# A change to a kernel

A Trainium2 kernel in raw Bass. Each change is traced through the code before it is run; then its result is given, and at the end why.

## The inputs

From the reference program:

~~~python
D_MODEL = 1024
BATCH = 1
SEQ = 512
DEPTH = 2
GRID_W = 64
CTX_LEN = 256
EXPAND = 2
D_INNER = EXPAND * D_MODEL
HG_HEAD_DIM = 128
HG_HEADS = D_INNER // HG_HEAD_DIM
HG_STREAMS = 5
FT_GROUPS = 8
FT_GROUP_DIM = D_INNER // FT_GROUPS
CHUNK = 64
N_MIXERS = 2
N_HGRN = (DEPTH + 1) // 2
N_FOURIER = DEPTH // 2
EPS = 1e-6
DEPTH_2 = 1
N_META = 16
D_RNN = 1024
N_RNN_HEADS = 4
RNN_HEAD_DIM = D_RNN // N_RNN_HEADS
RNN_CONV_WIDTH = 4
RG_LRU_C = 8.0
D_CONV = 1024
CONV_WIDTH = 31
D_FF = 2816
FFN_RESIDUAL_WEIGHT = 0.5
IN_SIZES = (D_RNN, D_RNN, D_CONV, D_CONV, D_MODEL, D_MODEL)
IN_TOTAL = sum(IN_SIZES)
IN_SPLITS = tuple(int(v) for v in np.cumsum(IN_SIZES)[:-1])
_drawn_inputs = setup_inputs
def setup_inputs(seed=0):
    out = dict(first_inputs(seed))
    for name, value in second_inputs(seed + 1).items():
        if name != "x":
            out[name + "_2"] = value
    return out
def setup_inputs(seed=0):
    import zlib
    import numpy as np
    out = dict(_drawn_inputs(seed))
    spreads = {}
    factors = {'ctx': 7.924,
     'c_ctx': 8.0,
     'ada_b': 4.779,
     'norm_g': 3.14,
     'hg_lb_logits': 6.511,
     'hg_norm_g': 4.358,
     'ffn1_norm_2': 6.461,
     'mix_norm_2': 6.388,
     'b_in_2': 9.824,
     'rnn_conv_b_2': 12.127,
     'rg_b_a_2': 61.123,
     'rg_b_x_2': 49.451,
     'conv_dw_b_2': 64.0,
     'conv_ln_g_2': 61.368,
     'conv_ln_b_2': 200.0,
     'conv_b_proj_2': 200.0,
     'ffn2_norm_2': 21.987,
     'final_norm_2': 21.067}
    for name, (base, spread) in spreads.items():
        noise = np.random.default_rng([zlib.crc32(name.encode()), seed]).standard_normal(out[name].shape)
        drawn = base * np.exp(spread * noise) if base else spread * noise
        out[name] = __import__('jax').numpy.asarray(drawn.astype(out[name].dtype))
    for name, factor in factors.items():
        out[name] = (out[name] * factor).astype(out[name].dtype)
    return out
~~~

## The kernel

This version passes the check below. Parts that the changes do not touch are left out, as marked.

~~~python
from contextlib import ExitStack
import numpy as np
import concourse.bass as bass
from concourse import mybir
F32 = mybir.dt.float32
F32R = mybir.dt.float32r
I32 = mybir.dt.int32
ALU = mybir.AluOpType
ACT = mybir.ActivationFunctionType
ds = bass.ds
P = 128
D = 1024
KD = D // P
E = 2048
HEADS = E // P
T = 512
TT = T // P
TC = 256
CT = TC // P
TA = TC + T
AT = TA // P
GROUPS = 8
META = 16
TM = META + T
HALF = TM // 2
# ... lines 26 to 32 left out
EARLY = 4
# ... lines 34 to 37 left out
LATE = 2
# ... lines 39 to 41 left out
BF = 258
HALF_T = T // 2
FOLD = TT // 2
# ... lines 45 to 62 left out
        self.eng, self.sem, self.base, self.i, self.per, self.n = eng, sem, 0, 0, 0, 0
# ... lines 64 to 66 left out
    def wait(self, lag=0):
        self.eng.wait_ge(self.sem, self.i * self.per + self.base + self.n - lag)
    def link(self, instruction):
        self.mark(instruction)
        self.wait()
# ... lines 72 to 80 left out
        self.nc, self.at, self.start = nc, start, start
    def take(self, name, shape, dt=F32):
        size = int(np.prod(shape[1:])) * 4
        tensor = self.nc.alloc_sbuf_tensor_at(name, shape, dt, offset=self.at)
        self.at += (size + 31) // 32 * 32
        return tensor
# ... lines 87 to 99 left out
def halves(ap):
    return ap.rearrange("p (a b) -> p a b", a=2)
def program(nc, wts, ada_in, gate_in, x_in, ctx_in, meta_in, vec_in, mask_in, ident_in, dft_in, chan_in, out):
    nblocks = wts.shape[0]
    with ExitStack() as top:
        def sem(name):
            return top.enter_context(nc.semaphore(name))
# ... lines 107 to 111 left out
        ones_d = g.take("ones_d", [P, P])
        ones_h = g.take("ones_h", [P, P])
        ident = g.take("ident", [P, P])
        eps = g.take("eps", [P, 1])
# ... lines 116 to 121 stand in the diff
        gates = g.take("gates", [P, 16, 2])
        scale = g.take("scale", [P, 3, KD])
# ... lines 124 to 163 left out
        x1 = f.take("x1", [P, KD, T])
        n1 = {k: f.take(f"n1_{k}", [P, 2 if k == "tmp" else 1, T]) for k in ("sum", "sq", "tmp")}
# ... lines 166 to 179 left out
        h_now, h_fold = f.take("h_now", [P, T]), f.take("h_fold", [P, T])
# ... lines 181 to 186 left out
        hb = b.take("hb", [P, KD, TM])
        n2 = {k: b.take(f"n2_{k}", [P, 2 if k == "tmp" else 1, TM]) for k in ("sum", "sq", "tmp")}
        n_hi, n_lo = b.take("n_hi", [P, KD, TM], F32R), b.take("n_lo", [P, KD, TM], F32R)
# ... lines 190 to 206 left out
        pp, odd_taps = mk.take("pp", [P, 2, TM]), n2["tmp"][:, 1, 0:T]
        m = m.over()
        mg_hi, mg_lo = m.take("mg_hi", [P, KD, T], F32R), m.take("mg_lo", [P, KD, T], F32R)
        mt, centred_sq = m.take("mt", [P, 2, T]), m.take("centred_sq", [P, KD, T])
        m = b.over()
        fin = m.take("fin", [P, KD, T])
        ps = top.enter_context(nc.psum_tensor("ps", [P, 8, T], F32))
# ... lines 214 to 239 left out
        def residual_sems(tag):
            return {k: sem(f"{tag}_{k}") for k in ("res", "sq", "add")}
# ... lines 242 to 249 stand in the diff
        h_folded, z_out, cos_done = sem("h_folded"), sem("z_out"), sem("cos_done")
        p_hi_done, p_split = sem("p_hi_done"), sem("p_split")
# ... lines 252 to 254 left out
        for f_ in ("f1", "f2"):
            sems = {k: sem(f"{f_}_{k}") for k in ("scaled", "gate", "up", "product", "hi", "lo")}
            ffn |= {f"{f_}{c}": (sems, n_ * 8) for n_, c in enumerate("abc")}
# ... lines 258 to 260 left out
        ln_pe, ln_act, ln_dve, ln_sum = sem("ln_pe"), sem("ln_act"), sem("ln_dve"), sem("ln_sum")
        ln_norm, ln_silu, ln_hi, ln_lo = [sem(f"ln_{n}") for n in ("norm", "silu", "hi", "lo")]
# ... lines 263 to 265 left out
        nf_hi, nf_lo = y_lo[:, 0:KD], y_lo[:, KD:2 * KD]
        def col(name, j, n=1):
            return vec[:, ds(VEC[name] + j, n)]
        def row(t, j):
            return t[:, j] if isinstance(j, int) else t[:, ds(j, 1)].rearrange("p a n -> p (a n)")
        def tree(l):
            if l == 0:
                return f_st[:]
            at = TA - (TA >> (l - 1))
            return f_tree[:, :, at:at + (TA >> l)]
        def siblings(l):
# ... lines 277 to 282 stand in the diff
            def __init__(self):
# ... lines 284 to 332 left out
        def _(pool):
# ... lines 334 to 358 left out
            pool.dma_start(x1[:], x_in).then_inc(x1_in_s, 16)
            pool.wait_ge(y_cut, HEADS)
            pool.dma_start(F_raw[:], dft_in[:, 0:FOLD]).then_inc(dft_in_s, 16)
# ... lines 362 to 365 left out
        def _(pe):
# ... lines 367 to 373 left out
            def take(k):
                s, use = st.slot(k)
                pe.wait_ge(lo_ready[s], use + 2)
                return s
            def tiles(s, outs, xs, ks, start, stop, first=0):
                for n, k in enumerate(ks):
                    c = slice((first + n) * P, (first + n + 1) * P)
                    last = three(outs, w_hi[:, s, c], w_lo[:, s, c], *xs(k),
                                 start=start and n == 0, stop=stop and n == len(ks) - 1)
                return last
# ... lines 384 to 390 left out
            def mean(N, n, src, added=None, bank=6):
                if added:
                    pe.wait_ge(added["add"], KD + 1)
                else:
                    pe.wait_ge(N["sum"], 1)
                if n == TM:
                    for q in range(2):
                        last = nc.tensor.matmul(ps[:, 6 + q, 0:HALF], ones_d[:], src[:, q * HALF:(q + 1) * HALF],
                                                start=True, stop=True)
# ... lines 400 to 405 stand in the diff
            pe.sem_inc(w_used[1], 1)
# ... lines 407 to 409 left out
            for n, (raw_, a, b_) in enumerate(ADA_LOADS):
# ... lines 411 to 425 left out
            pe.wait_ge(N0C["root"], 1)
            def tile(t):
                return slice(t * P, (t + 1) * P)
            def as_cut(N, xs, earlier=0):
                def of(k):
                    pe.wait_ge(N["lo"], k + 1 + earlier)
                    return xs(k)
                return of
            def pe_head(i, j):
# ... lines 435 to 437 left out
                def begin_output():
                    k, n = next(parts)
                    xs = as_cut({"lo": y_cut}, whole(y_hi, y_lo))
# ... lines 441 to 444 left out
                    at, half = k // EARLY * KD, (KD - (LATE if k >= EARLY else 0)) // 2
# ... lines 446 to 449 left out
                def project(k, part):
# ... lines 451 to 454 left out
                    if part == "a":
                        s = take(k)
                        free(k)
                        xs = whole(h_hi, h_lo)
                        tiles(s, [ps[:, a]], as_cut(N0, xs) if j is None and k == 0 else xs, range(4), True, False)
                    elif part == "b":
                        xs = whole(h_hi, h_lo)
# ... lines 462 to 465 left out
                    elif part == "c":
                        xs = whole(hc_hi, hc_lo, 0, TC)
# ... lines 468 to 590 left out
            for i in range((KD - EARLY) // 2):
                st.enter(0, 4)
                for a in range(2):
                    for q in range(2):
                        s = take(a * 2 + q)
                        if q == 0:
                            pe.wait_ge(RC["res"], (3, 5, 7, 8)[i * 2 + a])
# ... lines 598 to 604 stand in the diff
                tiles(s, [ps[:, k]], whole(nf_hi, nf_lo), range(KD), True, True).then_inc(w_used[s], 1)
            def turn(c):
                pe.wait_ge(h_folded, c + 1)
                for t in range(TT):
                    last = nc.tensor.transpose(ps[:, 4, tile(t)], h_fold[:, tile(t)], ident[:])
                last.then_inc(pe_ft, 1)
            def over_tokens(c):
                pe.wait_ge(dft_split["dve"], 1)
                pe.wait_ge(dve_ft, c * 2 + 2)
                for t in range(TT):
                    part, m_ = divmod(t, FOLD)
                    o, at = ((ps[:, 6, 0:BF], slice(0, BF)), (ps[:, 7, 0:HALF_T], slice(HALF_T, T)))[part]
# ... lines 617 to 620 left out
            xs, second = as_cut(N1, whole(nf_hi, nf_lo)), KD // 2
# ... lines 622 to 649 left out
            def pe_group(i, j):
# ... lines 651 to 675 left out
                def begin_output(k):
# ... lines 677 to 681 left out
                    tiles(s, [ps[:, k]], whole(y_hi, y_lo), range(KD), True, False).then_inc(w_used[s], 1)
# ... lines 683 to 699 left out
            for k in range(EARLY):
                s = take(k)
                tiles(s, [ps[:, k]], last_y, range(KD, 2 * KD), False, True).then_inc(w_used[s], 1)
            st.leave(1)
            residual(RF, (KD - EARLY) // 2, 2, whole(y_hi, y_lo), T, done=EARLY)
# ... lines 705 to 712 stand in the diff
            def last_rows(R, N, done, h_, n, count):
                st.enter(0, 2)
                s = []
                for half in range(2):
                    xs = half_of(*h_, half, n)
                    for a in range(2):
# ... lines 719 to 725 stand in the diff
                st.leave(1)
            def feed_forward(tags, before_, N, last_tag, n, x_, h_, late_mean, N_next):
# ... lines 728 to 731 left out
                def first(k):
# ... lines 733 to 735 left out
                def one(S, i, before, xs):
                    st.enter(i, 2)
                    for k, reader in ((0, "scaled"), (1, "up")):
# ... lines 739 to 742 left out
                        tiles(s, o, inner if k else xs, range(KD), True, True).then_inc(w_used[s], 1)
                before_R = before_
                for tag, count in zip(tags, FF_GROUPS):
                    S, before = ffn[tag]
                    early = 0 if before else 1
                    if early:
                        one(S, 0, 0, first)
                        if halves_:
                            pe.wait_ge(RF["add"], KD + 1)
                            nc.tensor.matmul(ps[:, 4], ones_d[:], n1["sum"][:, 0], start=True, stop=True
                                             ).then_inc(NFIN["mean"], 1)
# ... lines 754 to 758 left out
                    pe.wait_ge(S["scaled"], before + count + 1)
                    if tag in half_done:
                        residual(R, KD // 2 - 1, 1, as_cut(S, hs, before + 1), n, count)
                        last_rows(R, N_next, half_done[tag], h_, n, count)
                        continue
                    residual(R, KD // 2, 1, as_cut(S, hs, before + 1), n, count)
                    pe.wait_ge(R["res"], KD + (2 if tag == tags[-1] else 1))
# ... lines 766 to 772 stand in the diff
                    s = take(k)
                    if k in WIDE:
                        p_ = WIDE.index(k)
                        pe.wait_ge(mx_acc, i * 14 + 3 + (WIDE[p_ - 2] if p_ > 1 else WIDE[p_ - 2] - 14))
                        xs = halved(n_hi, n_lo) if k < 6 else whole(n_hi, n_lo, META, TM)
                        o = bank2(2 * (p_ % 2)) if k < 6 else [ps[:, 2 * (p_ % 2)]]
                        tiles(s, o, xs if k else as_cut(NMIX, xs), range(KD), True, True).then_inc(w_used[s], 1)
# ... lines 780 to 784 left out
                    for m_ in range(2):
                        last = tiles(s, bank2(4 + 2 * m_), halved(xr_hi, xr_lo), range(2), True, True, 2 * m_)
                    last.then_inc(w_used[s], 1)
            st.leave(KD // 2)
            def from_scan(k):
# ... lines 790 to 796 stand in the diff
                        pe.wait_ge(mx_acc, KD // 2 * 14 + min(2, k + 1))
                    else:
                        pe.wait_ge(YA["res"], 2 + k - 3)
# ... lines 800 to 808 stand in the diff
            def ln_mean(bank, n, src):
                pe.wait_ge(ln_sum, n)
                nc.tensor.matmul(ps[:, bank], ones_d[:], src, start=True, stop=True).then_inc(ln_pe, 1)
            pe.wait_ge(mx_dve, (KD // 2 - 1) * 12)
# ... lines 813 to 819 stand in the diff
            s0 = take(0)
            for n in range(KD + second):
                if n < KD:
                    done = tiles(s0, [ps[:, 0]], xs, [n], n == 0, n == KD - 1, n)
# ... lines 824 to 836 left out
            for a in range(2):
                pe.wait_ge(YA["res"], 2 * KD + 1 + a)
                s = take(a)
                tiles(s, [ps[:, 2 * a]], mg, range(KD), True, True).then_inc(w_used[s], 1)
            st.leave(1)
            residual(RM, KD // 2 - 1, 1, mg, T, done=2)
# ... lines 843 to 848 stand in the diff
            own = Own(act, own_s["act"])
            run = nc.scalar.activation
            def cut(k, n=BLK):
# ... lines 852 to 854 left out
                run(w_hi[:, s, 0:n], w_raw[:, s, 0:n], ACT.Copy).then_inc(hi_ready[s], 1)
# ... lines 856 to 860 left out
            def root(N, acc, rt_, floor=eps[:]):
                act.wait_ge(N["mean"], 1)
                run(rt_, acc, ACT.Sqrt, bias=floor).then_inc(N["root"], 1)
            def norm_hi(N, hi, tmp, shift):
                for k in range(KD):
                    act.wait_ge(N["tmp"], k + 1)
                    run(hi(k), tmp(k), ACT.Identity, bias=shift(k)).then_inc(N["hi"], 1)
            def squares(R, src, sq):
                for k in range(KD):
                    if k > 1:
                        act.wait_ge(R["add"], k - 1)
                    run(sq(k), src(k), ACT.Square).then_inc(R["sq"], 1)
            def square_one(R, m_, src, sq, credit):
                act.wait_ge(R["res"], m_ + (1 + credit))
                act.wait_ge(R["add"], m_ + 2)
                run(sq, src, ACT.Square).then_inc(R["sq"], 1)
# ... lines 877 to 885 left out
            run(rgc[:, 1], rgc[:, 0], ACT.Exp, scale=-1.0).then_inc(small["act"], 1)
# ... lines 887 to 1032 left out
            def residual(R, trips, nb, src, sq, sums, ahead=True, done=0, square_first=True):
# ... lines 1034 to 1047 left out
                else:
# ... lines 1049 to 1053 left out
                    for a in range(2):
                        if sums:
                            square_one(R, one_last * 2 + a, src(one_last * 2 + a), sq, 2)
            for k in range(EARLY):
                square_one(RC, k, x1[:, k], n1["sq"][:, 0], 2)
# ... lines 1059 to 1065 stand in the diff
                run(row(z_rows, i * 2 + k), ps[:, k], ACT.Silu).then_inc(z_out, 1)
            def turned_hi(c):
                act.wait_ge(pe_ft, c * 2 + 1)
                run(t_hi[:], ps[:, 4], ACT.Copy).then_inc(act_ft, 1)
            def frequencies_hi(c):
# ... lines 1071 to 1073 left out
                run(row(g_hi, c)[:, 0:HALF_T + 1], p_cos[:], ACT.Copy).then_inc(act_ft, 1)
# ... lines 1075 to 1077 left out
            run(F_hi[:], F_raw[:], ACT.Copy).then_inc(dft_split["act"], 1)
            gate_row(0, 1)
            act.wait_ge(chan_in_s, 16)
            run(C_hi[:], C_raw[:], ACT.Copy).then_inc(dft_split["act"], 1)
# ... lines 1082 to 1097 left out
            def act_group(i, j):
                def spectrum_hi(a):
# ... lines 1100 to 1104 left out
                    run(p_hi[:, a], ps[:, a], ACT.Copy).then_inc(p_hi_done, 1)
# ... lines 1106 to 1109 left out
                def output_hi(m_):
                    if j is not None:
                        act.wait_ge(dve_ft, j * 4 + (DVE_U + 1 + 2 * m_))
                        run(row(y_hi, j * 2 + m_), yg[:], ACT.Copy).then_inc(act_ft, 1)
# ... lines 1114 to 1134 left out
            def raw_residual(R, N, blocks, src, hi, gain, sq):
                st.enter(0, sum(blocks))
                done = 0
                for m_, nb in enumerate(blocks):
# ... lines 1139 to 1142 left out
                    run(hi(m_), src(m_), ACT.Identity, bias=zero[:], scale=gain(m_)).then_inc(N["hi"], 1)
                    act.wait_ge(R["add"], m_ + 1)
                    run(sq, src(m_), ACT.Square).then_inc(R["sq"], 1)
                st.leave(1)
            act.wait_ge(meta_scaled, 1)
            run(xg_hi[:, :, 0:META], meta_g[:], ACT.Copy).then_inc(meta_hi, 1)
            raw_residual(RF, NF1, (1,) * EARLY + (2,) * (KD - EARLY), lambda m_: row(x1, m_),
                         lambda m_: row(xg_hi, m_)[:, META:TM],
                         lambda m_: fgain[:, ds(m_, 1)], n1["sq"][:, 0])
            fetch_root()
            root(NF1, ps[:, 6:8, 0:HALF], halves(rate1[:]), eps_sq[:])
# ... lines 1154 to 1160 stand in the diff
                def one(S, j, before, passed):
                    i = j + passed
# ... lines 1163 to 1168 left out
                    run(row(hi, i)[:, c0:TM], product[:, 0:n], ACT.Copy).then_inc(S["hi"], 1)
# ... lines 1170 to 1183 left out
            def half_square(R, n, a, half):
                c, m_ = n // 2, KD - 2 + a
                act.wait_ge(R["res"], 2 + m_ + 2 * half + 1)
                act.wait_ge(R["add"], KD)
# ... lines 1188 to 1196 stand in the diff
            block_norm(NMIX)
            with hinted(act, 0, KD // 2) as i:
                st.enter(i, 14)
                own.enter(i, 4)
                def out_of(k, dst, func, bias):
# ... lines 1202 to 1204 left out
                    run(halves(dst) if n == TM else dst, acc, func, bias=bias).then_inc(mx_acc, 1)
                def heads_out(dst, bias):
                    for a in range(2):
                        last = run(halves(dst[:, a]), ps[:, 4 + 2 * a:6 + 2 * a, 0:HALF], ACT.Sigmoid,
                                   bias=col(bias, i * 2 + a))
# ... lines 1210 to 1224 left out
                for a in range(2):
                    dve(2 + a)
                    run(xr_hi[:, a], xr[:, a], ACT.Copy).then_inc(mx_act, 1)
# ... lines 1228 to 1246 left out
                for a in range(2):
                    dve(7 + a)
                    run(pp[:, a], pp[:, a], ACT.Sqrt, bias=tiny[:]).then_inc(mx_act, 1)
# ... lines 1250 to 1253 left out
                for a in range(2):
                    dve(9 + a)
                    run(row(a_hi, i * 2 + a), yst[:, a], ACT.Copy).then_inc(mx_act, 1)
# ... lines 1257 to 1264 left out
            for k in range(KD):
                act.wait_ge(ln_dve, k + 1)
                run(centred_sq[:, k], cv[:, k], ACT.Square).then_inc(ln_act, 1)
                if k == KD // 2 - 1:
                    after(0)
            fetch_root()
# ... lines 1271 to 1277 stand in the diff
                if k in (1, 5):
                    after(k // 5)
                act.wait_ge(ln_norm, k + 1)
                run(cv[:, k], cv[:, k], ACT.Silu, bias=col("ln_b", k)).then_inc(ln_silu, 1)
                act.wait_ge(ln_silu, k + 1)
                run(n_hi[:, k, 0:T], cv[:, k], ACT.Copy).then_inc(ln_hi, 1)
            st.leave(1)
            with hinted(act, 0, KD // 2) as i:
                st.enter(i, 2)
                for a in range(2):
                    after(a)
                    act.wait_ge(mg_sum, i * 2 + (a + 1))
                    run(row(mg_hi, i * 2 + a), mt[:, a], ACT.Copy).then_inc(mg_hi_s, 1)
            st.leave(KD // 2)
            raw_residual(RM, NF2, (1,) * KD, lambda m_: row(hb, m_)[:, META:TM], lambda m_: row(n_hi, m_)[:, META:TM],
                         lambda m_: col("ffn2_g", m_), n2["sq"][:, 0, 0:T])
            fetch_root()
            root(NF2, ps[:, 6], rate2[:, 0:T])
            feed_forward(("f2a", "f2b", "f2c"), RD2, T, True, sg, hid, hid_hi, lambda: None)
# ... lines 1297 to 1304 stand in the diff
        def _(dve):
# ... lines 1306 to 1308 left out
            tt, ts, stt = v.tensor_tensor, v.tensor_scalar, v.scalar_tensor_tensor
# ... lines 1310 to 1316 left out
            def sum_squares(R, n, acc, sq):
                for k in range(n):
                    dve.wait_ge(R["sq"], k + 1)
                    if k:
                        dve.wait_ge(R["add"], k)
# ... lines 1322 to 1330 stand in the diff
                            dve.wait_ge(N["lo"], k - 1)
                        stt(tmp(k), src(k), gain(k), rt_, ALU.mult, ALU.mult).then_inc(N["tmp"], 1)
                    if k:
                        dve.wait_ge(N["hi"], k)
                        stt(lo(k - 1), tmp(k - 1), shift(k - 1), hi(k - 1).bitcast(F32), ALU.add, ALU.subtract
                            ).then_inc(N["lo"], 1)
# ... lines 1337 to 1343 left out
            def close_sums(R, N, acc, sq):
                dve.wait_ge(R["sq"], KD + 1)
                dve.wait_ge(R["add"], KD + 1)
                tt(acc, acc, sq, ALU.add).then_inc(N["sum"], 1)
# ... lines 1348 to 1353 left out
            for tag in ("f1a", "f2a"):
                dve.sem_inc(ffn[tag][0]["scaled"], 1)
                dve.sem_inc(ffn[tag][0]["up"], 1)
                dve.sem_inc(ffn[tag][0]["lo"], 1)
# ... lines 1358 to 1362 left out
            v.memset(zero[:], 0.0).then_inc(consts_set, 1)
# ... lines 1364 to 1366 left out
            tt(lbt[:, 1:3], lb, lbt[:, 0:1].broadcast_to([P, 2, 2 * HEADS]), ALU.subtract).then_inc(consts_set, 1)
# ... lines 1368 to 1391 left out
            dve.sem_inc(N0["sum"], 1)
            sum_squares(R0C, KD, st_sum[:, 1, 0:TC], lambda k: st_tmpc[:, k % 2])
            dve.wait_ge(R0C["add"], KD)
            dve.sem_inc(N0C["sum"], 1)
# ... lines 1396 to 1426 left out
            def dve_head(i, j, f):
# ... lines 1428 to 1443 left out
                def modulation():
# ... lines 1445 to 1450 left out
                    for n in range(KD):
                        for a, raw in enumerate((gate_raw[:], w_raw[:, s])):
                            src = raw[:, n * P:(n + 1) * P]
# ... lines 1454 to 1605 left out
            def early_row(k):
                dve.wait_ge(early_done, k + 1)
                stt(x1[:, k], ps[:, k], gates[:, k, 0:1], x1[:, k], ALU.mult, ALU.add).then_inc(RC["res"], 1)
# ... lines 1609 to 1616 left out
            def residual(R, trips, nb, out_row, factor, n, sums, N=None, ahead=True, done=0):
                if sums and not done:
                    open_sums(R, *sums)
                def one(i, cuts, last=False):
                    for a in range(2):
# ... lines 1622 to 1631 left out
                        stt(r_, acc, factor(m_), r_, ALU.mult, ALU.add).then_inc(R["res"], 1)
# ... lines 1633 to 1646 left out
            residual(RC, (KD - EARLY) // 2, 2, lambda m_: row(x1, m_), lambda m_: row(gates, m_)[:, 0:1], T,
                     sums, N1, done=EARLY)
# ... lines 1649 to 1656 stand in the diff
                c = c + later
                of_c = (lambda t: t[:, c:c + 1]) if isinstance(c, int) else (lambda t: t[:, ds(c, 1)])
                shift = ada1[:, c, 0:1] if isinstance(c, int) else row(ada1, c)[:, 0:1]
                gain = of_c(scale[:, 2])
                own.link(stt(h_now[:], row(x1, c), gain, n1["sq"][:, 0], ALU.mult, ALU.mult))
# ... lines 1662 to 1665 left out
                ts(of_c(h_mid), h_now[:, HALF_T:HALF_T + 1], shift, None, ALU.add).then_inc(h_folded, 1)
# ... lines 1667 to 1669 left out
            def cosines(c):
                mid = h_mid[:, c:c + 1] if isinstance(c, int) else h_mid[:, ds(c, 1)]
                dve.wait_ge(pe_ft, c * 2 + 2)
                stt(p_cos[:], middle[:], mid, ps[:, 6, 0:HALF_T + 1], ALU.mult, ALU.add).then_inc(cos_done, 1)
            def frequencies_lo(c):
                dve.wait_ge(act_ft, c * 2 + 2)
                hi, lo = row(g_hi, c).bitcast(F32), row(g_lo, c)
                tt(lo[:, HALF_T + 1:T], ps[:, 7, 1:HALF_T], hi[:, HALF_T + 1:T], ALU.subtract)
# ... lines 1678 to 1683 stand in the diff
            after(1)
            dve.wait_ge(dft_split["act"], 2)
# ... lines 1686 to 1757 left out
            def raw_residual(R, N, blocks, bank, src, factor, gain, hi, lo, add):
                st.enter(0, sum(blocks))
                done = 0
                for m_, nb in enumerate(blocks):
# ... lines 1762 to 1765 left out
                    stt(src(m_), ps[:, bank(m_)], factor(m_), src(m_), ALU.mult, ALU.add).then_inc(R["res"], 1)
                    after(done - 1)
                    dve.wait_ge(N["hi"], m_ + 1)
                    stt(lo(m_), src(m_), gain(m_), hi(m_).bitcast(F32), ALU.mult, ALU.subtract).then_inc(N["lo"], 1)
# ... lines 1770 to 1773 left out
            def spread(a, n):
                return vec[:, VEC[a]:VEC[a] + KD].unsqueeze(2).broadcast_to([P, KD, n])
# ... lines 1776 to 1778 left out
            tt(meta_g[:], meta[:], spread("ffn1_g", META), ALU.mult).then_inc(meta_scaled, 1)
# ... lines 1780 to 1792 left out
            def add_both(m_):
                tt(n1["sum"][:, 0], n1["sum"][:, 0], n1["sq"][:, 0], ALU.add)
                return stt(both_sum[:, META:TM], n1["sq"][:, 0], fgain_sq[:, ds(m_, 1)], both_sum[:, META:TM],
                           ALU.mult, ALU.add)
            raw_residual(RF, NF1, (1,) * EARLY + (2,) * (KD - EARLY),
                         lambda m_: m_ if m_ < EARLY else 2 * (m_ % 2), lambda m_: row(x1, m_),
                         lambda m_: row(gates, m_ + KD)[:, 0:1],
# ... lines 1800 to 1807 stand in the diff
                    i = j + passed
                    acc = [ps[:, 2 * k:2 * k + 2, 0:HALF] if n == TM else ps[:, 2 * k] for k in range(2)]
                    g_, p_, r_ = [halves(t_[:]) if n == TM else t_[:, 0:n] for t_ in (gated, product, rate_)]
# ... lines 1811 to 1816 left out
                    dve.wait_ge(S["lo"], i + (before + 1))
# ... lines 1818 to 1822 left out
                    dve.wait_ge(S["hi"], i + (before + 1))
                    tt(row(lo, i)[:, c0:TM], product[:, 0:n], row(hi, i)[:, c0:TM].bitcast(F32),
                       ALU.subtract).then_inc(S["lo"], 1)
# ... lines 1826 to 1839 left out
            def half_row(R, n, a, half, tag):
# ... lines 1841 to 1846 left out
                stt(x, ps[:, 2 * a + half, 0:c], 0.5, x, ALU.mult, ALU.add).then_inc(R["res"], 1)
            def half_sum(R, N, n, a, half):
# ... lines 1849 to 1851 left out
                acc = n2["sum"][:, 0, c]
                tt(acc, acc, (n2["sq"], n2["tmp"])[a][:, 0, c], ALU.add).then_inc(N["sum"] if a else R["add"], 1)
# ... lines 1854 to 1860 stand in the diff
            def final_norm(ks):
                def of():
                    for k in ks:
                        own.mark(stt(hb[:, k, META:TM], x1[:, k], col("final_g", k), n1["sq"][:, 0],
# ... lines 1865 to 1868 left out
            dve.wait_ge(NF1["root"], 1)
# ... lines 1870 to 1877 left out
            with hinted(dve, 0, KD // 2) as i:
# ... lines 1879 to 1886 left out
                def tap(a, t):
                    dst = (row(cv, i * 2 + a), odd_taps)[t % 2]
                    src = vpad[:, META + t:META + t + T]
# ... lines 1890 to 1918 left out
                for t in range(RW):
                    for a in range(2):
                        src = xpad[:, a, t:t + TM]
# ... lines 1922 to 1930 left out
                        else:
                            own.wait()
                            stt(xr[:, a], src, w_, xr[:, a], ALU.mult, ALU.add).then_inc(mx_dve, 1)
# ... lines 1934 to 1951 left out
                for a in range(2):
                    actv(3 + a)
                    tt(ii[:, a], ii[:, a], xr[:, a], ALU.mult)
                    stt(pp[:, a], (gvs, ggs)[a][:], 1.0, pp[:, a], ALU.add, ALU.mult).then_inc(mx_dve, 1)
# ... lines 1956 to 1971 left out
                some_taps(6)
# ... lines 1973 to 1979 stand in the diff
            total, other = centred_sq[:, KD - 1], centred_sq[:, KD - 2]
# ... lines 1981 to 1992 left out
            tt(total, total, other, ALU.add).then_inc(ln_sum, 1)
            after(2)
            gated(2, 2)
            dve.wait_ge(ln_pe, 1)
# ... lines 1997 to 2004 left out
            for k in range(2, KD):
                if k == 4:
                    after(0)
                dve.wait_ge(ln_act, k + 1)
# ... lines 2009 to 2011 left out
                own.mark(tt(dst, dst, centred_sq[:, k], ALU.add))
            own.wait()
# ... lines 2014 to 2023 stand in the diff
                    after(0)
# ... lines 2025 to 2028 left out
                if k < KD:
                    stt(cv[:, k], cv[:, k], col("ln_g", k), lroot, ALU.mult, ALU.mult).then_inc(ln_norm, 1)
# ... lines 2031 to 2050 left out
            raw_residual(RM, NF2, (1,) * KD, lambda m_: 2 * (m_ % 2), lambda m_: row(hb, m_)[:, META:TM], lambda m_: 1.0,
                         lambda m_: col("ffn2_g", m_), lambda m_: row(n_hi, m_)[:, META:TM],
                         lambda m_: row(n_lo, m_)[:, META:TM], lambda m_: tt(total, total, square, ALU.add))
            dve.wait_ge(NF2["root"], 1)
            own.link(v.reciprocal(rate2[:, 0:T], rate2[:, 0:T]))
            feed_forward(("f2a", "f2b", "f2c"), RD2, NOUT, T, True, rate2, sg, hid, hid_hi, hid_lo,
                         (lambda: None,))
# ... lines 2058 to 2064 stand in the diff
            row_(0, 0)
            add_square(RD2, KD - 2, n2["sum"][:, 0, 0:T], n2["sq"][:, 0, 0:T])
            row_(1, 0)
# ... lines 2068 to 2082 stand in the diff
def _blocks(w, ks=None):
    w = np.asarray(w)
    k, m = w.shape[0] // P, w.shape[1] // P
    tiles = w.reshape(k, P, m, P).transpose(2, 1, 0, 3)
    groups, at = [], 0
# ... lines 2088 to 2094 left out
def _stream(i):
# ... lines 2096 to 2110 left out
    def feed_forward(name):
        gu, down = _blocks(i[name + "_w_gu_2"][0])[0], _blocks(i[name + "_w_down_2"][0], FF_GROUPS)
        blocks, at = [], 0
# ... lines 2114 to 2164 left out
    return masks, np.eye(P, dtype=np.float32), np.ascontiguousarray(seq), np.ascontiguousarray(chan)
def kernel(**inputs):
# ... lines 2167 to 2170 left out
    masks, ident, seq, chan = _tables()
# ... lines 2172 to 2182 left out
~~~

## The check

Each version is built for the chip and then run in the instruction-level simulator with its race detector on. The run must end, and the outputs must be finite and agree with the reference within bounds. A version can fail by a data race, a semaphore race, a deadlock, NaN or inf, wrong values, a read of memory that it has not written, or a refusal by the build. The simulator fills memory that was never written with NaN and refuses most reads of bytes that still belong to an earlier tile. The race detector takes semaphore waits and drains, with what follows from them, as order. Queue order serves between TensorE's matmuls and transposes, except in the row-tile case below; on another engine it does not order a compute instruction's write after an earlier compute instruction's read, whatever the distance. It also counts as data races, when nothing orders them, two engines on one PSUM bank and 32-partition quadrant, reads included; two matmuls from different row tiles of one tiling mode into one bank and quadrant; and two Pool instructions in which different Q7 cores both read or both write the same 16 partitions, the cores being counted from each operand's start partition. A wait on an engine's compute instruction covers its earlier compute instructions. Most reads of SBUF or PSUM bytes last written under another tensor's name are refused, padding included.

## Change 1, to the kernel above

~~~diff
--- before.py
+++ after.py
@@ -116,6 +116,7 @@
         zero = g.take("zero", [P, 1])
         tiny = g.take("tiny", [P, 1])
         eps_sq = g.take("eps_sq", [P, 1])
+        inv = g.take("inv", [P, 8])
         unused, warm = g.take("unused", [P, 1]), g.take("warm", [P, 1])
         ada0 = g.take("ada0", [P, 16, 2])
         ada1 = g.take("ada1", [P, 16, 2])
@@ -242,8 +243,9 @@
         def norm_sems(tag, *steps):
             return {k: sem(f"{tag}_{k}") for k in steps}
         N0, N0C, N1, NMIX = [norm_sems(t, "sum", "mean", "root", "tmp", "hi", "lo") for t in ("n0", "n0c", "n1", "nmix")]
-        NFIN, NOUT = norm_sems("nfin", "mean", "root", "hi", "lo"), norm_sems("nout", "sum", "mean", "root", "lo")
-        NF1, NF2 = [norm_sems(t, "sum", "mean", "root", "hi", "lo") for t in ("nf1", "nf2")]
+        NFIN, NOUT = norm_sems("nfin", "mean", "root"), norm_sems("nout", "sum", "mean", "root", "lo")
+        NF1, NF2 = [norm_sems(t, "mean", "root", "hi", "lo") for t in ("nf1", "nf2")]
+        inverse_ready, spread_done = sem("inverse_ready"), sem("spread_done")
         R0, R0C, RC, RF, RD1, RM, RD2 = [
             residual_sems(t) for t in ("r0", "r0c", "rc", "rf", "rd1", "rm", "rd2")]
         meta_scaled, meta_hi = sem("meta_scaled"), sem("meta_hi")
@@ -277,6 +279,12 @@
             return tree(l).rearrange("p d (m h) -> p d m h", h=2)
         def rate(j):
             return rgc[:, 6:8].rearrange("p a k -> p (a k)")[:, ds(j, 1)]
+        def token_tiles(n):
+            return [*range(0, n - P + 1, P), *([n - P] if n % P else [])]
+        def over_two(bank, n):
+            return ps[:, bank:bank + 2].rearrange("p a b -> p (a b)")[:, 0:n]
+        def roots_in(bank, n):
+            return ps[:, bank, 0:2 * n:2]
         def hinted(eng, first, end):
             return nc.Fori(first, end, engines=[eng.engine], hint_back_edge=True)
         class Stream:
@@ -400,6 +408,19 @@
                 else:
                     last = nc.tensor.matmul(ps[:, bank, 0:n], ones_d[:], src[:, 0:n], start=True, stop=True)
                 last.then_inc(N["mean"], 1)
+            def token_means(bank, src, n):
+                for t, a in enumerate(token_tiles(n)):
+                    last = nc.tensor.matmul(ps[:, bank, 2 * t:2 * t + 2], src[:, a:a + P], ones_d[:, 0:2],
+                                            start=True, stop=True)
+                return last
+            def spread(count, bank, diagonals, n):
+                pe.wait_ge(inverse_ready, count)
+                m_ = min(n, T)
+                last = nc.tensor.matmul(ps[:, bank, 0:m_], ones_h[:], diagonals[:, 0:m_], start=True, stop=True)
+                if n > T:
+                    last = nc.tensor.matmul(ps[:, bank + 1, 0:n - T], ones_h[:], diagonals[:, T:n],
+                                            start=True, stop=True)
+                last.then_inc(spread_done, 1)
             def tile_cols(t):
                 return slice(t * P, (t + 1) * P)
             pe.sem_inc(w_used[0], 1)
@@ -598,7 +619,10 @@
                         tiles(s, [ps[:, 2 * a]], whole(y_hi, y_lo), range(q * KD, (q + 1) * KD), q == 0, q == 1
                               ).then_inc(w_used[s], 1)
                 st.leave(1)
-            mean(N1, T, n1["sum"][:, 0])
+            pe.wait_ge(N1["sum"], 1)
+            token_means(6, n1["sum"][:, 0], T).then_inc(N1["mean"], 1)
+            spread(1, 7, h_fold[:], T)
+            nc.tensor.matmul(ps[:, 5], ones_h[:], h_fold[:], start=True, stop=True).then_inc(N1["mean"], 1)
             def gates_of(i, k):
                 s = take(k)
                 pe.wait_ge(z_out, i * 2 + (k + 1))
@@ -705,8 +729,10 @@
             def mean_of_half(N, n, half):
                 c = n // 2
                 pe.wait_ge(N["sum"], half + 1)
-                nc.tensor.matmul(ps[:, 6 + half, 0:c], ones_d[:], n2["sum"][:, 0, half * c:(half + 1) * c],
-                                 start=True, stop=True).then_inc(N["mean"], 1)
+                token_means(6 + half, n2["sum"][:, 0, half * c:(half + 1) * c], c).then_inc(N["mean"], 1)
+            def spread_half(half):
+                c = HALF_T
+                spread(4 + half, 4 + half, n2["tmp"][:, 1, half * c:(half + 1) * c], c)
             def half_of(hi, lo, half, n):
                 c = slice(TM - n + half * (n // 2), TM - n + (half + 1) * (n // 2))
                 return lambda k: ([hi[:, k, c]], [lo[:, k, c]])
@@ -719,7 +745,13 @@
                         if half == 0:
                             s.append(take(a))
                             pe.wait_ge(R["res"], KD - 2 + a + 1)
-                        last = tiles(s[a], [ps[:, 2 * a + half, 0:n // 2]], xs, range(count), True, True)
+                        o, split = [ps[:, 2 * a + half, 0:n // 2]], count
+                        if half and a:
+                            split = count // 2
+                            tiles(s[a], o, xs, range(split), True, False)
+                            spread_half(0)
+                        first = split % count
+                        last = tiles(s[a], o, xs, range(first, count), not first, True, first)
                         last.then_inc(w_used[s[a]] if half else done, 1)
                         if half and a == 0:
                             mean_of_half(N, n, 0)
@@ -766,7 +798,9 @@
                     before_R = R
             feed_forward(("f1a", "f1b", "f1c"), RF, NF1, RD1, TM, (xg_hi, xg_lo), (hid1_hi, hid1_lo),
                          lambda: mean(NF1, TM, both_sum, RF), NMIX)
-            mean(NMIX, TM, n2["sum"][:, 0])
+            pe.wait_ge(NMIX["sum"], 1)
+            token_means(6, n2["sum"][:, 0], TM).then_inc(NMIX["mean"], 1)
+            spread(2, 4, n2["tmp"][:, 1], TM)
             with hinted(pe, 0, KD // 2) as i:
                 st.enter(i, 14)
                 for k in range(14):
@@ -790,7 +824,7 @@
                 late = k - (KD - 2)
                 pe.wait_ge(mx_dve, (KD // 2 - 1) * 12 if late < 0 else KD // 2 * 12 - 1 + late)
                 return whole(a_hi, a_lo)(k)
-            def rnn_out(ks, aside=None):
+            def rnn_out(ks, asides={}):
                 st.enter(0, len(ks))
                 for n, k in enumerate(ks):
                     if k < 4:
@@ -800,9 +834,9 @@
                     s = take(n)
                     o, xs = [ps[:, YA_BANK[k % 4]]], from_scan if k == 0 else whole(a_hi, a_lo)
                     first = 0
-                    if aside and n == 0:
-                        first = 2
-                        tiles(s, o, xs, range(first), True, False)
+                    for at, aside in asides.items() if n == 0 else ():
+                        tiles(s, o, xs, range(first, at), not first, False, first)
+                        first = at
                         aside()
                     tiles(s, o, xs, range(first, KD), not first, True, first).then_inc(w_used[s], 1)
                 st.leave(1)
@@ -813,7 +847,10 @@
             rnn_out((0, 1, 2, 3))
             ln_mean(6, 1, centred_sq[:, KD - 1])
             rnn_out((4, 5))
-            rnn_out((6, 7), lambda: ln_mean(7, 2, centred_sq[:, 0]))
+            def ln_variance():
+                pe.wait_ge(ln_sum, 2)
+                token_means(7, centred_sq[:, 0], T).then_inc(ln_pe, 1)
+            rnn_out((6, 7), {2: ln_variance, 5: lambda: spread(3, 6, odd_taps, T)})
             st.enter(0, 2)
             pe.wait_ge(YA["res"], 7)
             xs, second = as_cut({"lo": ln_lo}, whole(n_hi, n_lo)), KD // 2
@@ -843,6 +880,7 @@
             feed_forward(("f2a", "f2b", "f2c"), RM, NF2, RD2, T, (n_hi, n_lo), (hid_hi, hid_lo),
                          lambda: mean(NF2, T, n2["sum"][:, 0], RM), NOUT)
             mean_of_half(NOUT, T, 1)
+            spread_half(1)
         @block.scalar
         def _(act):
             st = Stream()
@@ -1059,7 +1097,9 @@
             residual(RC, (KD - EARLY) // 2, 2, lambda m_: row(x1, m_), n1["sq"][:, 0], True, done=EARLY)
             fetch_root()
             act.wait_ge(N1["sum"], 1)
-            root(N1, ps[:, 6], n1["sq"][:, 0])
+            root(N1, roots_in(6, TT), inv[:, 0:TT])
+            act.wait_ge(N1["mean"], 2)
+            run(n1["sq"][:, 0], ps[:, 5], ACT.Copy).then_inc(N1["root"], 1)
             norm_hi(N1, lambda k: nf_hi[:, k], lambda k: n1["tmp"][:, k % 2], lambda k: ada1[:, k, 0:1])
             def gate_row(i, k):
                 after(k)
@@ -1154,7 +1194,7 @@
             def block_norm(N):
                 fetch_root()
                 act.wait_ge(N["sum"], 1)
-                root(N, ps[:, 6:8, 0:HALF], halves(n2["sq"][:, 0]))
+                root(N, roots_in(6, TT + 1), inv[:, 0:TT + 1])
                 norm_hi(N, lambda k: n_hi[:, k], lambda k: n2["tmp"][:, k % 2], lambda k: zero[:])
             def feed_forward(tags, last_R, n, last, gated, product, hi, aside):
                 c0 = TM - n
@@ -1188,9 +1228,8 @@
                 run((n2["sq"], n2["tmp"])[a][:, 0, half * c:(half + 1) * c],
                     hb[:, m_, TM - n + half * c:TM - n + (half + 1) * c], ACT.Square).then_inc(R["sq"], 1)
             def half_root(N, n, half):
-                c = n // 2
                 act.wait_ge(N["mean"], half + 1)
-                run(n2["sq"][:, 0, half * c:(half + 1) * c], ps[:, 6 + half, 0:c], ACT.Sqrt, bias=eps[:]
+                run(inv[:, half * TT:half * TT + FOLD], roots_in(6 + half, FOLD), ACT.Sqrt, bias=eps[:]
                     ).then_inc(N["root"], 1)
             feed_forward(("f1a", "f1b", "f1c"), RD1, TM, False, sg1, hid1, hid1_hi,
                          lambda: root(NFIN, ps[:, 4], n1["sq"][:, 0]))
@@ -1271,7 +1310,7 @@
             after(1)
             st.leave(1)
             act.wait_ge(ln_pe, 2)
-            run(n2["sq"][:, 0, 0:T], ps[:, 7], ACT.Sqrt, bias=eps[:]).then_inc(ln_act, 1)
+            run(inv[:, 0:TT], roots_in(7, TT), ACT.Sqrt, bias=eps[:]).then_inc(ln_act, 1)
             run(warm[:], zero[:], ACT.Silu)
             st.enter(0, 2)
             for k in range(KD):
@@ -1297,8 +1336,8 @@
             fetch_root()
             half_square(RD2, T, 0, 0)
             half_square(RD2, T, 1, 0)
+            half_root(NOUT, T, 0)
             half_square(RD2, T, 0, 1)
-            half_root(NOUT, T, 0)
             half_square(RD2, T, 1, 1)
             half_root(NOUT, T, 1)
         @block.vector
@@ -1322,9 +1361,21 @@
                         tt(acc, acc, sq(k), ALU.add).then_inc(R["add"], 1)
                     else:
                         v.tensor_copy(acc, sq(k)).then_inc(R["add"], 1)
-            def norm_apply(N, src, gain, shift, tmp, rt_, hi, lo):
+            def inverse(count, n, diagonals, at=0):
+                m_, rest = n // P, n % P
+                tiles_ = len(token_tiles(n))
+                own.link(v.reciprocal(inv[:, at:at + tiles_], inv[:, at:at + tiles_]))
+                last = stt(diagonals[:, 0:m_ * P].rearrange("p (t s) -> p t s", s=P),
+                           ident[:].unsqueeze(1).broadcast_to([P, m_, P]), float(P),
+                           inv[:, at:at + m_].unsqueeze(2).broadcast_to([P, m_, P]), ALU.mult, ALU.mult)
+                if rest:
+                    last = ts(diagonals[:, m_ * P:n], ident[:, P - rest:P], inv[:, at + m_:at + m_ + 1], float(P),
+                              ALU.mult, ALU.mult)
+                last.then_inc(inverse_ready, 1)
+            def norm_apply(N, count, n, diagonals, src, gain, shift, tmp, rt_, hi, lo):
                 dve.wait_ge(N["root"], 1)
-                own.link(v.reciprocal(rt_, rt_))
+                inverse(count, n, diagonals)
+                dve.wait_ge(spread_done, count)
                 for k in range(KD + 1):
                     if k < KD:
                         if k > 1:
@@ -1649,8 +1700,8 @@
             own.link(stt(scale[:, 2], ada1[:, 8:16, 0:1].rearrange("p k n -> p (k n)"), 1.0,
                          vec[:, VEC["norm_g1"]:VEC["norm_g1"] + KD], ALU.add, ALU.mult))
             own.mark(ts(shift2[:], ada1[:, 0:8, 0:1].rearrange("p k n -> p (k n)"), 2.0, None, ALU.mult))
-            norm_apply(N1, lambda k: x1[:, k], lambda k: scale[:, 2, k:k + 1], lambda k: ada1[:, k, 0:1],
-                       lambda k: n1["tmp"][:, k % 2], n1["sq"][:, 0], lambda k: nf_hi[:, k], lambda k: nf_lo[:, k])
+            norm_apply(N1, 1, T, h_fold[:], lambda k: x1[:, k], lambda k: scale[:, 2, k:k + 1], lambda k: ada1[:, k, 0:1],
+                       lambda k: n1["tmp"][:, k % 2], ps[:, 7], lambda k: nf_hi[:, k], lambda k: nf_lo[:, k])
             def fold(c, later=0):
                 if later:
                     dve.wait_ge(pe_ft, c * 2 + 1)
@@ -1678,6 +1729,7 @@
                 tt(lo[:, 0:HALF_T + 1], p_cos[:], hi[:, 0:HALF_T + 1], ALU.subtract).then_inc(dve_ft, 1)
             st.enter(0, 2)
             after(0)
+            dve.wait_ge(N1["root"], 2)
             fold(0)
             dve.wait_ge(dft_split["act"], 1)
             tt(F_lo[:], F_raw[:], F_hi[:].bitcast(F32), ALU.subtract).then_inc(dft_split["dve"], 1)
@@ -1800,8 +1852,8 @@
                          lambda m_: fgain[:, ds(m_, 1)], lambda m_: row(xg_hi, m_)[:, META:TM],
                          lambda m_: row(xg_lo, m_)[:, META:TM], add_both)
             def block_norm(N, name):
-                norm_apply(N, lambda k: hb[:, k], lambda k: col(name, k), lambda k: zero[:],
-                           lambda k: n2["tmp"][:, k % 2], n2["sq"][:, 0], lambda k: n_hi[:, k], lambda k: n_lo[:, k])
+                norm_apply(N, 2, TM, n2["tmp"][:, 1], lambda k: hb[:, k], lambda k: col(name, k), lambda k: zero[:],
+                           lambda k: n2["tmp"][:, k % 2], over_two(4, TM), lambda k: n_hi[:, k], lambda k: n_lo[:, k])
             def feed_forward(tags, last_R, N, n, last, rate_, gated, product, hi, lo, meanwhile):
                 c0 = TM - n
                 def one(S, j, before, aside, passed=0):
@@ -1854,7 +1906,7 @@
             def half_inverse(N, n, half):
                 c = slice(half * (n // 2), (half + 1) * (n // 2))
                 dve.wait_ge(N["root"], half + 1)
-                own.link(v.reciprocal(n2["sq"][:, 0, c], n2["sq"][:, 0, c]))
+                inverse(4 + half, n // 2, n2["tmp"][:, 1, c], half * TT)
             def invert_final():
                 dve.wait_ge(NFIN["root"], 1)
                 own.link(v.reciprocal(n1["sq"][:, 0], n1["sq"][:, 0]))
@@ -1973,7 +2025,7 @@
                 assert not taps
             st.leave(KD // 2)
             own.leave(KD // 2)
-            lroot = n2["sq"][:, 0, 0:T]
+            lroot = ps[:, 6]
             def gated(n, k):
                 st.wait_done(dve, n)
                 tt(gate[:, 0, k], ps[:, YA_BANK[k % 4]], gate[:, 0, k], ALU.mult).then_inc(YA["res"], 1)
@@ -2014,10 +2066,11 @@
             tt(total, total, other, ALU.add).then_inc(ln_sum, 1)
             gated(0, 4)
             after(1)
+            dve.wait_ge(ln_act, KD + 1)
+            inverse(3, T, odd_taps)
             gated(1, 5)
             st.leave(1)
-            dve.wait_ge(ln_act, KD + 1)
-            own.link(v.reciprocal(lroot, lroot))
+            dve.wait_ge(spread_done, 3)
             st.enter(0, 2)
             for k in range(KD + 1):
                 if k == 2:
@@ -2058,7 +2111,7 @@
             def finished(half, ks):
                 c, x = slice(half * HALF_T, (half + 1) * HALF_T), META + half * HALF_T
                 for k in ks:
-                    stt(fin[:, k, c], hb[:, k, x:x + HALF_T], col("out_g", k), n2["sq"][:, 0, c], ALU.mult, ALU.mult
+                    stt(fin[:, k, c], hb[:, k, x:x + HALF_T], col("out_g", k), ps[:, 4 + half, 0:HALF_T], ALU.mult, ALU.mult
                         ).then_inc(NOUT["lo"], 1)
             row_ = lambda a, half: half_row(RD2, T, a, half, "f2c")
             st.enter(0, 2)
@@ -2068,15 +2121,18 @@
             half_sum(RD2, NOUT, T, 0, 0)
             half_sum(RD2, NOUT, T, 1, 0)
             row_(0, 1)
+            half_inverse(NOUT, T, 0)
             half_sum(RD2, NOUT, T, 0, 1)
-            half_inverse(NOUT, T, 0)
+            dve.wait_ge(spread_done, 4)
+            finished(0, range(0, 2))
             row_(1, 1)
-            finished(0, range(0, 2))
+            finished(0, range(2, 3))
             half_sum(RD2, NOUT, T, 1, 1)
             st.leave(1)
-            finished(0, range(2, 6))
+            finished(0, range(3, 6))
             half_inverse(NOUT, T, 1)
             finished(0, range(6, KD))
+            dve.wait_ge(spread_done, 5)
             finished(1, range(KD))
 def _cols(a):
     return np.asarray(a).reshape(-1, P).T
~~~

### Trace

1. The hunks, in diff order.
 - `inv` [P,8] is added to `g`: 32 bytes.
 - Semaphores: NFIN loses `hi` and `lo`, NF1 and NF2 lose `sum`; `inverse_ready` and `spread_done` are added. Net two fewer.
 - Helpers `token_tiles`, `over_two`, `roots_in` are added.
 - PE gains `token_means` (two columns per 128 tokens) and `spread` (`ones_h` times a diagonal).
 - N1: means in bank 6, spread in banks 7 and 5, diagonal in `h_fold`.
 - Output halves: means in banks 6 and 7, spread in banks 4 and 5; `last_rows` splits its last tile loop.
 - NMIX: means in bank 6, spread in banks 4-5, diagonal in `n2["tmp"][:, 1]`.
 - `rnn_out` takes a dict of asides; LN variance goes to bank 7, its spread to bank 6 from `odd_taps`.
 - ACT: roots go to `inv`; N1 also copies bank 5 to `n1["sq"]`; `half_root(NOUT, T, 0)` moves before `half_square(RD2, T, 0, 1)`.
 - DVE: `inverse` is added, `norm_apply` has a new signature, `fold(0)` gets a wait, LN and the ending are reordered.

2. Arithmetic. `token_means` uses `src[:, a:a + P]` as stationary, so the output is [128 tokens, 2]. The `ones_d` columns are the same operand the old mean used. For n=528, `token_tiles` gives 0, 128, 256, 384, 400: five, matching `roots_in(6, TT + 1)` and `inv[:, 0:5]`. The fifth tile covers tokens 400..527, so tokens 512..527 sit on partitions 112..127. `ident[:, P - rest:P]` with rest=16 takes columns 112..127, so column j is nonzero at partition 112+j, the right one. For n=256 there are two tiles, at `inv[:,0:2]` and `inv[:,4:6]`, inside 8. `float(P)` times `ones_h` gives the plain reciprocal if `ones_h` holds 1/128. Its memset is left out, but the name and head size 128 match.

3. Does `start=True` five times in one bank destroy earlier columns? The Trainium skill's PSUM page says `first_mm` clears bits over the bank, not data, and nothing accumulates here. The small means survive.

4. N1 as a chain. PE waits N1 sum 1, then token_means make mean=1. ACT `root` writes `inv`, root=1. DVE `inverse` does a reciprocal under `own.link`, writes the diagonal to `h_fold`, inverse_ready=1. PE writes bank 7 (spread_done=1), then bank 5 (mean=2). ACT waits mean 2, copies to `n1["sq"]`, root=2, and only then runs `norm_hi`. DVE waits spread_done 1 and reads `ps[:, 7]`. No link depends on a later one.

5. Could `fold(0)` overwrite `h_fold` while PE's second matmul reads it, or read `n1["sq"]` early? `dve.wait_ge(N1["root"], 2)` stands before `fold(0)`, and root 2 follows mean 2, so both matmuls are complete. Does ACT's copy overwrite squares still being summed? `act.wait_ge(N1["sum"], 1)` follows the closing sum. For bank 7's next PE write, `over_tokens` waits `dve_ft` at 2, later on DVE than all eight reads. Older readers of banks 5 and 7 are ordered by `inverse_ready`, whose DVE signal itself follows an ACT wait.

6. NMIX. The diagonal occupies `n2["tmp"][:, 1]`, which `tmp(1)` later overwrites. `dve.wait_ge(spread_done, count)` with count 2 precedes the loop, so PE has finished reading. Bank 4 gets 512 columns and bank 5 gets 16; `over_two(4, TM)` reads exactly those 528. The `stt` has one PSUM tensor (`rt_`) and an SBUF source, legal under the one-PSUM-input rule. The mixer's first block takes `as_cut(NMIX, xs)`, waiting for `lo` up to 8, before the heads write banks 4-7; each `lo` follows its bank read. DVE is therefore done with 4 and 5.

7. LN. For k=6, `rnn_out` runs tiles 0-1, `ln_variance` (ln_pe=2), tiles 2-4, `spread(3, 6, ...)`, tiles 5-7. The calls pass range(0,2) first=0, range(2,5) first=2, range(5,8) first=5; only the first starts and only the last stops. Is there a cycle? k=6 needs YA res 5, given by `gated(0, 4)`, ahead of DVE's new wait on ln_act 9. That needs ln_pe 2, which the first aside gives. `inverse` follows and frees PE. k=7 needs res 6 from `gated(1, 5)`, after `inverse`. Slot cuts for this round: DVE has run `after(0)` and `after(1)`, ACT runs both before waiting on ln_pe. No cycle.

8. Is bank 6 among the gated outputs? `YA_BANK` is left out. The old `ln_mean(6, ...)` came after blocks 0-3 and its reader overlapped blocks 4 and 5, while `gated(2, 2)` read its block afterwards; so banks 0 and 1 of that list, and the third, cannot be 6. The mean readers of bank 6 precede the `inverse` signal on DVE. The second output bank of the following projection is not printed.

9. `odd_taps` had DVE readers. DVE queue order does not cover a write after a read, but `own.link` on the reciprocal waits on DVE itself and covers earlier instructions. `inv` is reused similarly: each ACT write follows long chains from the earlier DVE reads.

10. Ending. res goes 9, 10 for half 0 and 11, 12 for half 1. PE finishes half 1 a=0 and computes mean 1; ACT `half_root` 0 comes before any wait on res 11; DVE does `row_(0,1)`, then `inverse` (ready 4). PE, halfway through half 1 a=1, consumes it and writes bank 4. DVE sums ACT's square, waits spread_done 4, finishes blocks 0-1, then `row_(1, 1)`. PE needs nothing from after that point, so there is no deadlock. Half 1: sum 2, mean 2, root 2, ready 5, bank 5, spread_done 5.

11. In that split, `first = split % count` is 0 when split equals count, so unsplit tiles start properly; with the split it is count//2. Squares use `n2["tmp"][:, 0]`, diagonals slot 1: disjoint. `finished` increments `lo` in the same order. Hb rows 6 and 7 are read after the second `own.link`, which covers `row_(1, 1)`.

12. Removed semaphores: the printed uses of NF1 and NF2 are mean, root, hi, lo; NFIN's are mean and root. Printed `norm_apply` calls all match the new signature; whether a left-out N0 line calls it is not visible.

13. `ident` is newly read by DVE. Its load and first wait are left out, so the order of that read rests on an unseen line, though it comes after many waits on PE.

14. No fault is found in the printed lines. The riskiest access is `h_fold` and `n1["sq"]` around `fold(0)`, closed by `dve.wait_ge(N1["root"], 2)`. Remaining doubt lies in the unseen `ident` wait and bank choices. The forecast is a pass.

Verdict before the run: it passes the check (chance of passing: 77 in 100).

### Result

The version passed the check. It also gave the right result on a Trainium2 chip.

## Why change 1 passed

A near version failed with a data race:

~~~text
PsumBankConflict: PSUM bank conflict (core 0): Activation READ(ps) and the earlier DVE READ(ps) both use PSUM bank 7, partitions 0-31, and nothing orders them: the earlier instruction is DVE instruction #1140 and engine Activation is only synchronized with DVE instructions through #1138.
[cut]
~~~

From that version to this one:

~~~diff
--- before.py
+++ after.py
@@ -622,5 +622,6 @@
             pe.wait_ge(N1["sum"], 1)
             token_means(6, n1["sum"][:, 0], T).then_inc(N1["mean"], 1)
-            spread(1, 7, n1["tmp"][:, 1], T)
+            spread(1, 7, h_fold[:], T)
+            nc.tensor.matmul(ps[:, 5], ones_h[:], h_fold[:], start=True, stop=True).then_inc(N1["mean"], 1)
             def gates_of(i, k):
                 s = take(k)
@@ -1098,6 +1099,6 @@
             act.wait_ge(N1["sum"], 1)
             root(N1, roots_in(6, TT), inv[:, 0:TT])
-            act.wait_ge(spread_done, 1)
-            run(n1["sq"][:, 0], ps[:, 7], ACT.Copy).then_inc(N1["root"], 1)
+            act.wait_ge(N1["mean"], 2)
+            run(n1["sq"][:, 0], ps[:, 5], ACT.Copy).then_inc(N1["root"], 1)
             norm_hi(N1, lambda k: nf_hi[:, k], lambda k: n1["tmp"][:, k % 2], lambda k: ada1[:, k, 0:1])
             def gate_row(i, k):
@@ -1372,7 +1373,7 @@
                               ALU.mult, ALU.mult)
                 last.then_inc(inverse_ready, 1)
-            def norm_apply(N, count, n, src, gain, shift, tmp, rt_, hi, lo):
+            def norm_apply(N, count, n, diagonals, src, gain, shift, tmp, rt_, hi, lo):
                 dve.wait_ge(N["root"], 1)
-                inverse(count, n, tmp(1))
+                inverse(count, n, diagonals)
                 dve.wait_ge(spread_done, count)
                 for k in range(KD + 1):
@@ -1700,5 +1701,5 @@
                          vec[:, VEC["norm_g1"]:VEC["norm_g1"] + KD], ALU.add, ALU.mult))
             own.mark(ts(shift2[:], ada1[:, 0:8, 0:1].rearrange("p k n -> p (k n)"), 2.0, None, ALU.mult))
-            norm_apply(N1, 1, T, lambda k: x1[:, k], lambda k: scale[:, 2, k:k + 1], lambda k: ada1[:, k, 0:1],
+            norm_apply(N1, 1, T, h_fold[:], lambda k: x1[:, k], lambda k: scale[:, 2, k:k + 1], lambda k: ada1[:, k, 0:1],
                        lambda k: n1["tmp"][:, k % 2], ps[:, 7], lambda k: nf_hi[:, k], lambda k: nf_lo[:, k])
             def fold(c, later=0):
@@ -1852,5 +1853,5 @@
                          lambda m_: row(xg_lo, m_)[:, META:TM], add_both)
             def block_norm(N, name):
-                norm_apply(N, 2, TM, lambda k: hb[:, k], lambda k: col(name, k), lambda k: zero[:],
+                norm_apply(N, 2, TM, n2["tmp"][:, 1], lambda k: hb[:, k], lambda k: col(name, k), lambda k: zero[:],
                            lambda k: n2["tmp"][:, k % 2], over_two(4, TM), lambda k: n_hi[:, k], lambda k: n_lo[:, k])
             def feed_forward(tags, last_R, N, n, last, rate_, gated, product, hi, lo, meanwhile):
~~~

The change holds. It could most easily have broken where ACT and DVE each read the N1 spread result.

The near version let both engines go on the same signal, `spread_done` at 1. ACT ran `run(n1["sq"][:, 0], ps[:, 7], ACT.Copy)`, while DVE's `norm_apply` loop read `ps[:, 7]`. The message reports this: an Activation read and DVE read #1140, both in bank 7, with ACT synchronized only through #1138. #1140 is likely the loop's second `stt`. The rule comes from the check, and the Trainium skill's PSUM page agrees: two engines may not access one bank and quadrant together, reads included.

The passing version has PE spread twice. DVE reads bank 7. ACT waits `act.wait_ge(N1["mean"], 2)` and reads `ps[:, 5]`.

The second matmul follows the one that raises `spread_done`, so DVE may already be writing `n1["tmp"]` while it reads the diagonal. The diagonal therefore moves to `h_fold[:]`. `dve.wait_ge(N1["root"], 2)` stands before `fold(0)` overwrites it. The loop's waits on `N["hi"]` give the same order, because ACT runs `norm_hi` after its copy, so that wait may be redundant; dropping it is not run.

The trace in hindsight. The forecast was right. Steps 1 and 4 record the deciding fact, that DVE reads bank 7 and ACT bank 5, but the trace never asked whether two reads of one bank conflict. Step 14 instead named `h_fold` and `n1["sq"]` as the riskiest access, a hazard that is closed.

Step 10 is false in "PE needs nothing from after that point": PE still waits for `N["sum"]` at 2 and `inverse_ready` at 5. That same step lists both as supplied, so no cycle follows.

Step 7 names `gated(0, 4)` and `gated(1, 5)` as the sources of `YA["res"]` 5 and 6 without seeing where that count starts. The waits `2 + k - 3` and `2 * KD + 1 + a` suggest that it starts at 2; then 5 and 6 come from the gated reads of blocks 2 and 3, whose banks blocks 6 and 7 reuse. No cycle follows either way.

Step 8 rests on the left-out `YA_BANK` and does not treat its fourth entry. Step 13 rests on the unseen load of `ident`, and part of step 5 on unseen older bank readers. The pass settles these for the simulator, and the right result on a chip adds to it.

To carry over. When a matmul result in PSUM is read in place by one engine and also copied by another, check that an order or separate banks keep the two reads apart, and that the matmul's operand survives until any second matmul is done.
